# Hybrid block: windowed attention and gated recurrent heads between two norms

A Trainium2 kernel in raw Bass, and a series of changes to it. Each change is traced through the code, then its result is given.

The kernel walks four sequence tiles of 512 tokens, and in each tile the PE runs 34 weight tiles, 24 products each, from operands split into high and low parts. `between` slots the attention and recurrent-head matmuls among those products at fixed pairs of `w` and `m`, while the scalar, vector and Pool engines run loops over steps with the same numbers. The two PSUM banks of `turn_b` are shared: `sum_b` and `att_o` are its first bank, `value_b` and `out_b` its second, and `turn` writes both. Order between engines comes mostly from `Count` semaphores, which start at `per_tile` and are waited for with `after(tile, i)`. DMAs bring in inputs, tables and weights and carry the finished rows out.

## The inputs

The reference program's inputs, by name, type and shape:

~~~text
x: float32 [1, 2048, 1024]
w_norm_pre: float32 [1, 1024]
w_in: float32 [1, 1024, 3328]
attn_sinks: float32 [1, 8]
hgrn_lb: float32 [2, 512]
hgrn_norm: float32 [1, 128]
w_out: float32 [1, 1024, 1024]
w_norm_post: float32 [1, 1024]
~~~

## The kernel

This version passes the check below. Parts that the changes do not touch are left out, as marked.

~~~python
import math
from contextlib import ExitStack
import numpy as np
import concourse.bass as bass
from concourse import mybir
FP32 = mybir.dt.float32
FP32R = mybir.dt.float32r
INT32 = mybir.dt.int32
ALU = mybir.AluOpType
ACT = mybir.ActivationFunctionType
AX = mybir.AxisListType
P = 128
SEQ, D_MODEL = 2048, 1024
N = 512
TILES = SEQ // N
KT = D_MODEL // P
CHUNK = 64
CHUNKS = N // CHUNK
PAIRS = N // P
HEADS = 4
QT = 4
EPS = 1e-6
NEG_INF = -1e30
SCALE = 0.125
ROPE_THETA = 10000.0
K_TILE, V_TILE = 0, 1
Q0, Z0 = 2, 2 + QT
H0 = Z0 + QT
OUT0 = H0 + 4 * HEADS
WT = OUT0 + KT
ROPE_TILES = [K_TILE] + [Q0 + j for j in range(QT)]
RAW_SLOTS = 4
SPLIT_SLOT = [s for r in (4, 4, 4, 4, 4, 4, 4, 3, 3) for s in range(r)]
SPLIT_SLOT = SPLIT_SLOT * (TILES - 1) + [w % 4 for w in range(WT)]
assert len(SPLIT_SLOT) == TILES * WT and OUT0 == 26
SCORES0 = Z0 + 2
PAIR0 = H0 + 3
XSQ = [s for s in range(PAIR0 + 3, OUT0) if (s - 1 - H0) % 4 != 0][:KT]
MIXA = {SCORES0 + CHUNKS + 4: (0, 1), SCORES0 + CHUNKS + 5: (2, 3)}
H_PARTS = {OUT0 + 1: (0, 1, 2), OUT0 + 2: (3, 4, 5), OUT0 + 3: (6, 7)}
XSUM = 2
V_TURN = SCORES0
LAST = [(b, k) for ks in (range(KT - 2), range(KT - 2, KT)) for b in (0, 1) for k in ks] + [(b, k) for b in (2, 3) for k in range(KT)]
def forget(h):
    return H0 + 4 * h
def query(h):
    return H0 + 4 * h + 1
def value(h):
    return H0 + 4 * h + 2
def gate(h):
    return H0 + 4 * h + 3
def out_step(h):
    return gate(h) + (4 if h < HEADS - 1 else 2)
def before(i):
    return next((j for j in range(i - 1, -1, -1) if SPLIT_SLOT[j] == SPLIT_SLOT[i]), None)
def split_at(s):
    return [w for w in (s + 2, s + 3) if w - s == (2 if w % WT in (0, 1, 2, 31, 32, 33) else 3)]
def splits(t, s):
    return [t * WT + w for w in split_at(s) if 2 < t * WT + w < FRESH]
LATE = 6
FRESH = WT + LATE
DVE_LOW = range(3, FRESH)
FIRST_SPLIT = 2
ENTRY = [(w, k - lag, part) for first, last in ((0, 4), (4, 6), (6, 8)) for w in (K_TILE, V_TILE)
         for k in range(first, last + 1) for lag, part in ((0, 0), (1, 1), (1, 2)) if first <= k - lag < last]
Y_POOL = (0, 2)
FILL = {1: 1, 2: 2}
class Count:
    def __init__(self, sem, per_tile):
        self.sem, self.per_tile = sem, per_tile
    def start(self, engine):
        engine.sem_inc(self.sem, self.per_tile)
    def after(self, tile, i):
        assert -self.per_tile <= i < self.per_tile
        return tile * self.per_tile + (self.per_tile + i + 1)
def hybrid_block(nc, x, x_rows, weights, cos, sin, vectors, w_post, squares, out, kept):
    ctx = ExitStack()
    with ctx:
        def sb(name, shape, dt=FP32):
            return ctx.enter_context(nc.sbuf_tensor(name, [P] + shape, dt))
        def sem(name):
            return ctx.enter_context(nc.semaphore(name))
# ... lines 83 to 132 left out
        bank = [ctx.enter_context(nc.psum_tensor(f"bank{i}", [P, N], FP32)) for i in range(4)]
        head_b = bank[3]
        score_b, turn_b = (ctx.enter_context(nc.psum_tensor(n, [P, 2, N], FP32)) for n in ("score_b", "turn_b"))
        sum_b, att_o, value_b, out_b = turn_b[:, 0, :], turn_b[:, 0, :], turn_b[:, 1, :], turn_b[:, 1, :]
        def acc(w):
            return bank[w % 4 if w <= query(0) else w % 3]
# ... lines 139 to 148 left out
        def count(name, per_tile):
            return Count(sem(name), per_tile)
# ... lines 151 to 157 left out
        f_ln, f_sig, f_log, f_exp = (count(n, HEADS) for n in ("f_ln", "f_sig", "f_log", "f_exp"))
        p_exp, p_turned, v_win_ready = count("p_exp", PAIRS), count("p_turned", PAIRS), count("v_win_ready", 1)
        kv_ready, o_squared, o_rstd = (count(n, HEADS) for n in ("kv_ready", "o_squared", "o_rstd"))
        mixa_hi, mixh_hi = count("mixa_hi", QT), count("mixh_hi", HEADS)
# ... lines 162 to 184 left out
        def loaded(sems, uses, tile, i, n=1):
            return (sems, tile * (16 * n * uses) + 16 * n * (i + 1))
        def wait_raw(engine, i):
            engine.wait_ge(w_loaded[i % RAW_SLOTS], 16 * (i // RAW_SLOTS + 1))
        def uses(slot, start, end):
            return SPLIT_SLOT[start:end].count(slot)
        def wait_saved(engine, i):
            slot = SPLIT_SLOT[i]
            engine.wait_ge(w_saved[slot], 32 * uses(slot, LATE, min(i, FRESH)))
# ... lines 194 to 207 left out
        def state_pairs(t):
            return PAIRS if t + 1 < TILES else PAIRS - 1
        def chunk(c, n=1):
            return slice(c * CHUNK, (c + n) * CHUNK)
        def by_pair(ap):
            return ap.rearrange("p (q n) -> p q n", q=PAIRS)
        def pair(p):
            return slice(p * P, (p + 1) * P)
# ... lines 216 to 245 left out
            def load_tables(t):
                sp.wait_ge(roped.sem, roped.after(t - 1, -1))
                sp.dma_start(cos_t[:, :], cos[bass.ts(t, P), :]).then_inc(tables_loaded, 16)
                sp.dma_start(sin_t[:, :], sin[bass.ts(t, P), :]).then_inc(tables_loaded, 16)
# ... lines 250 to 261 left out
            def load_half(w, half):
                k = slice(half * KT // 2, (half + 1) * KT // 2)
                sp.dma_start(w_raw[:, w, k, :], weights[w * P:(w + 1) * P, half * KT // 2 * P:(half + 1) * KT // 2 * P].rearrange(
                    "p (k m) -> p k m", m=P)).then_inc(w_half[w] if half == 0 else w_loaded[w], 16)
            def load_first_x(k):
                sp.dma_start(x_in[:, k:k + 2, :], x[0:P, k * N:(k + 2) * N].rearrange("p (k n) -> p k n", n=N)).then_inc(x_quarter[k // 2], 16)
# ... lines 268 to 305 left out
        def _(pe):
            for c in (tile_done, x_summed, y_done, values_turned, scored, turned, weighed, kv_turned, a_done, u_done, o_done, o_summed):
                c.start(pe)
            def sum_x(tile):
                pe.wait_ge(y_read.sem, y_read.after(tile, -4))
                pe.wait_ge(x_added.sem, x_added.after(tile, KT - 2))
                pe.matmul(sum_b, ones, x_acc[:, :], start=True, stop=True).then_inc(x_summed.sem, 1)
            def products(t, w, m, last):
                k, part = m // 3, m % 3
                s = SPLIT_SLOT[t * WT + w]
                stationary, moving = ((w_hi, h_hi), (w_lo, h_hi), (w_hi, h_lo))[part]
                mm = pe.matmul(acc(w)[:, :], stationary[:, s, k, :], moving[:, k, :],
                               start=(m == 0), stop=(m == 3 * KT - 1), skip_group_check=True)
                if last:
                    mm.then_inc(tile_done.sem, 1)
            def out_product(t, half, k, b, part):
                w = OUT0 + 4 * half + k // 2
                mix, weight = ((mix_hi, w_hi), (mix_lo, w_hi), (mix_hi, w_lo))[part]
                mm = pe.matmul(y_bank[half][b][:, :], mix[:, k, b * P:(b + 1) * P],
                               weight[:, SPLIT_SLOT[t * WT + w], (k % 2) * 4:(k % 2) * 4 + 4, :].rearrange("p a m -> p (a m)"),
                               start=(k == 0 and part == 0), stop=(k == KT - 1 and part == 2), skip_group_check=True)
                if k == KT - 1 and part == 2:
                    mm.then_inc(y_done.sem, 1)
                return mm
            def scores(t, q):
                if q == 0:
                    pe.wait_ge(roped.sem, roped.after(t, QT))
                    pe.wait_ge(y_read.sem, y_read.after(t, -1))
                else:
                    pe.wait_ge(m_sub.sem, m_sub.after(t, q - 1))
                for h in range(HEADS):
                    if gate(h) + 1 == SCORES0 + 2 * q:
                        pe.wait_ge(kv_ready.sem, kv_ready.after(t, h))
                for odd in range(2):
                    for hp in range(2):
                        for g in range(2):
                            half = slice(64 * g, 64 * g + 64)
                            mm = pe.matmul(score_b[:, g, pair(2 * odd + hp)],
                                           queries[half, hp, 2 * q + odd, :, :].rearrange("p j n -> p (j n)"),
                                           k_slots[half, q:q + PAIRS + odd + 1:PAIRS + odd, :], start=True, stop=True)
                mm.then_inc(scored.sem, 1)
            def turn(t, q):
                pe.wait_ge(gated.sem, gated.after(t, q - 1))
                pe.wait_ge(p_normed.sem, p_normed.after(t, q))
                if q == 0:
                    pe.wait_ge(v_win_ready.sem, v_win_ready.after(t, 0))
                for b in range(8):
                    for j in range(2):
                        half = slice(64 * j, 64 * j + 64)
                        mm = pe.transpose(turn_b[:, j, chunk(b)], probs[half, b, :], ident[half, half])
                mm.then_inc(turned.sem, 1)
            def weigh(t, q):
                pe.wait_ge(p_turned.sem, p_turned.after(t, q))
                for odd in range(2):
                    for g in range(2):
                        i = 4 * g + 2 * odd
                        mm = pe.matmul(att_o[64 * g:64 * g + 64, 2 * P * odd:2 * P * (odd + 1)], v_win[:, 2 * q + odd, 64 * g:64 * g + 64],
                                       probs_t[:, i:i + 2, :].rearrange("p h n -> p (h n)"), start=True, stop=True)
                mm.then_inc(weighed.sem, 1)
            def turn_values(t):
                pe.wait_ge(tile_read.sem, tile_read.after(t, V_TILE))
                pe.wait_ge(y_read.sem, y_read.after(t, -2))
                for p in range(PAIRS):
                    mm = pe.transpose(value_b[:, pair(p)], v_t[:, pair(p)], ident)
                mm.then_inc(values_turned.sem, 1)
            def head_scores(t, h):
                pe.wait_ge(k_mid_done.sem, k_mid_done.after(t, h))
                pe.wait_ge(tile_read.sem, tile_read.after(t, value(h)))
                pe.wait_ge(m_sub.sem, m_sub.after(t, PAIRS - 1 if gate(h) >= SCORES0 + CHUNKS else (gate(h) - SCORES0) // 2))
                pe.wait_ge(o_rstd.sem, o_rstd.after(t, h - 2))
                for a, src in enumerate((k_mid, v_r)):
                    for p in range(PAIRS):
                        for j in range(2):
                            half = slice(64 * j, 64 * j + 64)
                            mm = pe.transpose(score_b[:, j, chunk(PAIRS * a + p)], src[half, pair(p)], ident[half, half])
                mm.then_inc(kv_turned.sem, 1)
                if t + 1 < TILES or h == 0:
                    pe.wait_ge(carried.sem, carried.after(t, h - 1))
                else:
                    pe.wait_ge(state_done.sem, state_done.after(t, h - 1))
                for p in range(PAIRS):
                    mm = pe.matmul(head_b[:, pair(p)], k_mid[:, pair(p)], q_mid[h % 2][:, pair(p)], start=True, stop=True)
                mm.then_inc(a_done.sem, 1)
            def head_states(t, h):
                pe.wait_ge(kv_ready.sem, kv_ready.after(t, h))
                pe.wait_ge(a_masked.sem, a_masked.after(t, h))
                for p in range(state_pairs(t)):
                    mm = pe.matmul(head_b[:, pair(p)], kv_tok[:, 0, pair(p)], kv_tok[:, 1, pair(p)], start=True, stop=True)
                mm.then_inc(u_done.sem, 1)
            def head_out(t, h):
                pe.wait_ge(state_done.sem, state_done.after(t, h))
                pe.wait_ge(o_gated.sem, o_gated.after(t, h - 1))
                for p in range(PAIRS):
                    empty = t == 0 and p == 0
                    mm = pe.matmul(out_b[:, pair(p)], kv_tok[:, 1, pair(p)], a_t[:, pair(p)],
                                   start=True, stop=empty, skip_group_check=True)
                    if not empty:
                        mm = pe.matmul(out_b[:, pair(p)], read_state[:, p, :], q_mid[h % 2][:, pair(p)],
                                       start=False, stop=True, skip_group_check=True)
                mm.then_inc(o_done.sem, 1)
            def head_sum(t, h):
                pe.wait_ge(o_low.sem, o_low.after(t, h))
                pe.matmul(score_b[:, 1, :], ones_r[:, :], o_sq_hi, start=True, stop=False, skip_group_check=True)
                pe.matmul(score_b[:, 1, :], ones_r[:, :], o_sq_lo, start=False, stop=True,
                          skip_group_check=True).then_inc(o_summed.sem, 1)
            def between(t, w, m):
                q, odd = divmod(w - SCORES0, 2)
                if w == XSUM and m == (0 if t else 16):
                    pe.wait_ge(stored[1], 32)
                    sum_x(t)
                if w == V_TURN and m == 4:
                    turn_values(t)
                if m == 4 and not odd:
                    if 0 <= q < PAIRS:
                        scores(t, q)
                    if 1 <= q <= PAIRS:
                        turn(t, q - 1)
                if w == out_step(0) and m == 12:
                    weigh(t, PAIRS - 1)
                for h in range(HEADS):
                    if w == out_step(h) and m == (12 if h < HEADS - 1 else 16):
                        head_out(t, h)
                    if w == gate(h) and m == 12:
                        head_scores(t, h)
                    if h and w == gate(h) + 1 and m == 16:
                        head_states(t, h)
                    if w == out_step(h) + 1 and m == (16 if h < HEADS - 1 else 18):
                        head_sum(t, h)
                if m == 20 and not odd and 1 <= q < PAIRS:
                    weigh(t, q - 1)
                if w == gate(0) + 1 and m == 20:
                    head_states(t, 0)
            pe.wait_ge(dve_setup, 1)
            for i in range(6):
                pe.matmul(head_b[:, 0:P], ones, ones, start=True, stop=True)
            for t in range(TILES):
                if t == 0:
                    for w, k, part in ENTRY:
                        if k == 0 and part == 0:
                            pe.wait_ge(y_read.sem, y_read.after(0, (2, 3)[w] - 8))
                            pe.wait_ge(hi_half[w], 1)
                        if k == 0 and part == 1:
                            pe.wait_ge(lo_half[w], 1)
                        if k == KT // 2 and part == 0:
                            pe.wait_ge(hi_split.sem, hi_split.after(0, w))
                        if k == KT // 2 and part == 1:
                            wait_split(pe, 0, w)
                        if w == K_TILE and part == 0:
                            for i in range(FILL.get(k, 0)):
                                pe.matmul(head_b[:, 0:P], ones, ones, start=True, stop=True)
                        if part == 0:
                            pe.wait_ge(h_hi_done.sem, h_hi_done.after(0, k))
                        if part == 2:
                            pe.wait_ge(h_lo_done.sem, h_lo_done.after(0, k))
                        products(t, w, 3 * k + part, 3 * k + part == 3 * KT - 1)
                for w in range(0 if t else V_TILE + 1, OUT0):
                    wait_split(pe, t, w)
                    if w < 4:
                        pe.wait_ge(y_read.sem, y_read.after(t, (2, 3, 1, 7)[w] - 8))
                    else:
                        pe.wait_ge(tile_read.sem, tile_read.after(t, w - (4 if w <= query(0) + 3 else 3)))
                    for m in range(3 * KT):
                        if w == 0 and m % 3 == 0:
                            pe.wait_ge(h_lo_done.sem, h_lo_done.after(t, m // 3))
                        between(t, w, m)
                        products(t, w, m, m == 3 * KT - 1)
                pe.wait_ge(mixa_lo.sem, mixa_lo.after(t, QT - 1))
# ... lines 473 to 507 left out
        def _(act):
            for c in (hi_split, swapped, gate_ln, gate_sig, f_ln, f_sig, f_log, f_exp, p_exp, p_turned, v_win_ready, kv_ready,
                      o_squared, o_rstd, mixa_hi, mixh_hi, x_squared, h_hi_done, y_squared, x_rstd, y_rstd, act_step):
                c.start(act)
# ... lines 512 to 515 left out
            def then(tile, instruction):
                instruction.then_inc(act_step.sem, 1)
                act.wait_ge(act_step.sem, act_step.after(tile, links[0]))
                links[0] += 1
            def split_hi(i):
                wait_slot(act, i)
                wait_saved(act, i)
                wait_raw(act, i)
                act.activation(w_hi[:, SPLIT_SLOT[i], :, :], w_raw[:, i % RAW_SLOTS, :, :], ACT.Copy).then_inc(hi_split.sem, 1)
            def log1p_exp(tile, src, dst):
                then(tile, act.activation(dst, src, ACT.Abs))
                then(tile, act.activation(dst, dst, ACT.Exp, scale=-1.0))
                return act.activation(dst, dst, ACT.Ln, bias=1.0)
            def gate_first(t, i):
                act.wait_ge(tile_read.sem, tile_read.after(t, Z0 + i if i < QT else gate(i - QT)))
                act.wait_ge(gate_done.sem, gate_done.after(t, i - 1))
                log1p_exp(t, g_b[:, :], g_a[:, :]).then_inc(gate_ln.sem, 1)
            def gate_second(t, i):
                act.wait_ge(gate_arg.sem, gate_arg.after(t, i))
                act.activation(g_a[:, :], g_a[:, :], ACT.Exp).then_inc(gate_sig.sem, 1)
            def exp_scores(t, q):
                act.wait_ge(m_sub.sem, m_sub.after(t, q))
                act.activation(sink_d[:, :], sink_d[:, :], ACT.Exp, scale=SCALE)
                act.activation(probs[:, :, :], probs[:, :, :], ACT.Exp, scale=SCALE).then_inc(p_exp.sem, 1)
            def rstd(tile, src, dst, width, bias=eps[:, :]):
                then(tile, act.activation(dst, src, ACT.Ln, scale=1.0 / width, bias=bias))
                return act.activation(dst, dst, ACT.Exp, scale=-0.5)
# ... lines 543 to 548 left out
            def round_h(tile, k):
                act.activation(h_hi[:, k, :], x_in[:, k, :], ACT.Copy, scale=w_pre[:, k:k + 1]).then_inc(h_hi_done.sem, 1)
            def square_y(t, half, b):
                i = 4 * half + b
                act.wait_ge(y_done.sem, y_done.after(t, i))
                act.wait_ge(y_squared.sem, y_squared.after(t, i - 1))
                act.activation(f_c[:, :], y_bank[half][b][:, :], ACT.Square, accum_out=y_sq[:, i:i + 1]).then_inc(y_squared.sem, 1)
            act.wait_ge(vec_loaded, 16)
            act.wait_ge(x_head, 16)
            def first_hi(w, half):
                k = slice(half * KT // 2, (half + 1) * KT // 2)
                act.wait_ge(w_half[w] if half == 0 else w_loaded[w], 16)
                act.activation(w_hi[:, w, k, :], w_raw[:, w, k, :], ACT.Copy).then_inc(hi_half[w] if half == 0 else hi_split.sem, 1)
# ... lines 562 to 578 left out
            for t in range(TILES):
                links[0] = 0
                for s in range(WT):
                    q, odd = divmod(s - SCORES0, 2)
                    h, kind = divmod(s - 1 - H0, 4) if H0 < s <= OUT0 else (0, None)
                    z = s - 1 - Z0 if 0 <= s - 1 - Z0 < QT else None
# ... lines 585 to 592 left out
                    if s - 1 in ROPE_TILES:
# ... lines 594 to 600 left out
                        copy.then_inc(swapped.sem, 1)
                    if z is not None:
                        gate_first(t, z)
                    if kind == 0:
                        act.wait_ge(tile_read.sem, tile_read.after(t, forget(h)))
                        log1p_exp(t, f_b[:, :], f_a[:, :]).then_inc(f_ln.sem, 1)
                    if not odd and 1 <= q <= PAIRS:
                        act.wait_ge(turned.sem, turned.after(t, q - 1))
                        act.activation(probs_t[:, :, :].rearrange("p b (j n) -> p j b n", j=2),
                                       turn_b[:, :, :].rearrange("p j (b n) -> p j b n", b=8), ACT.Copy).then_inc(p_turned.sem, 1)
                    if kind == 1:
                        act.wait_ge(f_scan.sem, f_scan.after(t, h))
                        act.activation(f_b[:, :], f_c[:, :], ACT.Exp, scale=-1.0)
                        act.activation(to_mid[:, h % 2, :], g_mid[:, :], ACT.Exp)
                        act.activation(to_end[:, h % 2, :], by_pair(f_c[:, :])[:, :, P - 1], ACT.Exp)
                        act.activation(f_d[:, :], f_c[:, :], ACT.Exp).then_inc(f_exp.sem, 1)
                    if kind == 3:
                        gate_first(t, QT + h)
                    for head in range(HEADS):
                        if s == gate(head):
                            act.wait_ge(kv_turned.sem, kv_turned.after(t, head))
                            act.activation(kv_tok[:, :, :].rearrange("p a (b j n) -> p j (a b) n", j=2, n=CHUNK),
                                           score_b[:, :, :].rearrange("p j (b n) -> p j b n", n=CHUNK), ACT.Copy).then_inc(kv_ready.sem, 1)
                    if z is not None:
                        gate_second(t, z)
                    if kind == 0:
                        act.wait_ge(f_arg.sem, f_arg.after(t, h))
                        act.activation(f_a[:, :], f_a[:, :], ACT.Exp).then_inc(f_sig.sem, 1)
                    if kind == 3:
                        gate_second(t, QT + h)
                    for head in range(HEADS):
                        if s == out_step(head) + 2:
                            act.wait_ge(head_mixed.sem, head_mixed.after(t, head))
                            act.activation(mix_hi[:, QT + head, :], h_mix[:, :], ACT.Copy).then_inc(mixh_hi.sem, 1)
                    for i in splits(t, s) if s > K_TILE + 1 or s + t == 0 else ():
                        split_hi(i)
                    if not odd and 0 <= q < PAIRS:
                        exp_scores(t, q)
                    if kind == 0:
                        act.wait_ge(f_gate.sem, f_gate.after(t, h))
                        act.activation(f_b[:, :], f_b[:, :], ACT.Ln).then_inc(f_log.sem, 1)
                    for head in range(HEADS):
                        if s == out_step(head):
                            act.wait_ge(o_done.sem, o_done.after(t, head))
                            act.activation(o_sq_hi, out_b, ACT.Square)
                            act.activation(o_sq[:, :], out_b, ACT.Square).then_inc(o_squared.sem, 1)
                        if s == out_step(head) + 1:
                            act.wait_ge(o_summed.sem, o_summed.after(t, head))
                            rstd(t, score_b[:, 1, :], o_scale[:, :], P).then_inc(o_rstd.sem, 1)
                    if s == V_TURN + 1:
                        turned_v = by_pair(value_b)
                        act.wait_ge(values_turned.sem, values_turned.after(t, 0))
                        act.activation(v_win[0:64, 0::2, :], turned_v[0:64, :, :], ACT.Copy)
                        act.activation(v_win[64:128, 2::2, :], turned_v[64:128, 0:PAIRS - 1, :], ACT.Copy)
                        act.activation(v_win[:, 1::2, :], turned_v, ACT.Copy).then_inc(v_win_ready.sem, 1)
                    for j in MIXA.get(s, ()):
                        act.wait_ge(gated.sem, gated.after(t, PAIRS - 1))
                        act.activation(mix_hi[:, j, :], q_gate[:, QT + j, :], ACT.Copy).then_inc(mixa_hi.sem, 1)
                    if s in XSQ and t + 1 < TILES:
                        square_x(t + 1, XSQ.index(s))
                    if s == OUT0 + 4:
                        for b in range(4):
                            square_y(t, 0, b)
                for b in range(4):
                    square_y(t, 1, b)
                    if b == 0:
                        act.wait_ge(y_biased.sem, y_biased.after(t, 0))
                    act.wait_ge(y_squared.sem, y_squared.after(t, 4 + b))
                    rstd(t, y_sq[:, 4 + b:5 + b], y_scale[:, b:b + 1], D_MODEL, y_bias[:, b:b + 1]).then_inc(y_rstd.sem, 1)
                if t + 1 < TILES:
                    for i in splits(t + 1, 0):
                        split_hi(i)
                    for b, cols in ((0, (0, 1)), (1, (0, 1)), (2, (0, 1)), (3, (0,)), (3, (1,))):
                        pieces = sum(2 - (i in Y_POOL) for i in range(b)) + cols[-1] + 1 - (b in Y_POOL)
                        act.wait_ge(finished.sem, finished.after(t, pieces - 1))
                        if b in Y_POOL:
                            act.wait_ge(finished_pool.sem, finished_pool.after(t, b // 2))
                        act.dma_start(out[bass.ds(t * N + b * P, P), cols[0] * N:(cols[-1] + 1) * N].rearrange("p (h n) -> p h n", n=N),
                                      q_gate[:, 2 * b + cols[0]:2 * b + cols[-1] + 1, :]).then_inc(stored[b // 2], 16)
            assert links[0] == act_step.per_tile, links[0]
        @block.vector
        def _(dve):
            for c in (tile_read, roped, gate_arg, f_gate, f_scan, a_masked, state_done, carried, o_gated,
                      head_mixed, m_sub, gated, p_normed, k_mid_done, gate_done, f_arg, f_d_scaled, h_lo_done, y_read, y_biased, finished, dve_step):
                c.start(dve)
            links = [0]
            def then(tile, instruction):
                instruction.then_inc(dve_step.sem, 1)
                dve.wait_ge(dve_step.sem, dve_step.after(tile, links[0]))
                links[0] += 1
            def low_h(tile, k):
                dve.wait_ge(h_hi_done.sem, h_hi_done.after(tile, k))
                dve.scalar_tensor_tensor(h_lo[:, k, :], x_in[:, k, :], w_pre[:, k:k + 1], h_hi[:, k, :],
                                         ALU.mult, ALU.subtract).then_inc(h_lo_done.sem, 1)
# ... lines 695 to 743 left out
            def per_chunk(ap):
                return ap.rearrange("p (c n) -> p c n", n=CHUNK)
# ... lines 746 to 764 left out
            def gate_scale(t, w, i):
                dve.wait_ge(tile_done.sem, tile_done.after(t, w))
                dve.wait_ge(gate_done.sem, gate_done.after(t, i - 1))
                dve.tensor_tensor(g_b[:, :], acc(w)[:, :], x_scale[:, :], ALU.mult).then_inc(tile_read.sem, 1)
            def gate_first(t, i):
                dve.wait_ge(gate_ln.sem, gate_ln.after(t, i))
                dve.scalar_tensor_tensor(g_a[:, :], g_b[:, :], 0.0, g_a[:, :], ALU.min, ALU.subtract).then_inc(gate_arg.sem, 1)
            def gate_second(t, i, dst):
                dve.wait_ge(gate_sig.sem, gate_sig.after(t, i))
                if i < QT:
                    dve.tensor_tensor(dst, g_b[:, :], g_a[:, :], ALU.mult).then_inc(gate_done.sem, 1)
                else:
                    dve.scalar_tensor_tensor(dst, g_b[:, :], w_head, g_a[:, :], ALU.mult, ALU.mult).then_inc(gate_done.sem, 1)
# ... lines 778 to 783 left out
            def carry_head(t, h):
                start = to_mid[:, h % 2, 0:1]
                dve.wait_ge(turned.sem, turned.after(t, PAIRS - 1))
                dve.wait_ge(u_done.sem, u_done.after(t, h))
                then(t, dve.scalar_tensor_tensor(pair_state[:, 0, :], carry[:, h, :], start, head_b[:, pair(0)], ALU.mult, ALU.add))
                for p in range(1, PAIRS):
                    step = to_next[:, p - 1:p]
                    if p < state_pairs(t):
                        follows = dve.scalar_tensor_tensor(pair_state[:, p, :], pair_state[:, p - 1, :], step, head_b[:, pair(p)],
                                                           ALU.mult, ALU.add)
                    last = dve.tensor_scalar(read_state[:, p, :], pair_state[:, p - 1, :], step, None, ALU.mult)
                    if p == PAIRS - 1:
                        last.then_inc(state_done.sem, 1)
                    if p < state_pairs(t):
                        then(t, follows)
                if t + 1 < TILES:
                    dve.tensor_scalar(carry[:, h, :], pair_state[:, PAIRS - 1, :], to_end[:, h % 2, PAIRS - 1:], None, ALU.mult).then_inc(carried.sem, 1)
# ... lines 801 to 805 left out
            def mix_head(t, h):
                dve.wait_ge(o_rstd.sem, o_rstd.after(t, h))
                dve.wait_ge(o_gated.sem, o_gated.after(t, h))
                dve.tensor_tensor(h_mix[:, :], h_mix[:, :], o_scale[:, :], ALU.mult).then_inc(head_mixed.sem, 1)
# ... lines 810 to 838 left out
            def copy_y(t, half, b):
                dve.wait_ge(y_squared.sem, y_squared.after(t, 4 * half + b))
                dve.tensor_tensor(q_gate[:, 2 * b + half, :], y_bank[half][b][:, :], w_post_t[:, half, :], ALU.mult).then_inc(y_read.sem, 1)
            for t in range(TILES):
                links[0] = 0
                for s in range(WT):
                    q, odd = divmod(s - SCORES0, 2)
                    h_of, kind = divmod(s - 1 - H0, 4) if H0 < s <= OUT0 else (0, None)
                    if kind == 3:
# ... lines 848 to 852 left out
                    if kind == 3:
                        gate_scale(t, gate(h_of), QT + h_of)
                    if kind == 0:
                        dve.wait_ge(tile_done.sem, tile_done.after(t, forget(h_of)))
                        dve.wait_ge(k_mid_done.sem, k_mid_done.after(t, h_of - 1))
                        dve.wait_ge(roped.sem, roped.after(t, QT))
                        dve.tensor_tensor(f_b[:, :], acc(forget(h_of))[:, :], x_scale[:, :], ALU.mult).then_inc(tile_read.sem, 1)
                    if s - 1 == V_TILE:
                        dve.wait_ge(tile_done.sem, tile_done.after(t, V_TILE))
                        dve.tensor_tensor(v_t[:, :], acc(V_TILE)[:, :], x_scale[:, :], ALU.mult).then_inc(tile_read.sem, 1)
                    for h in range(HEADS):
                        if s == out_step(h) + 1:
                            gate_head(t, h)
                        if s == out_step(h) + 2:
                            mix_head(t, h)
                            if h == HEADS - 1:
                                dve.wait_ge(mixh_hi.sem, mixh_hi.after(t, h))
                                dve.tensor_tensor(mix_lo[:, KT - 1, :], h_mix[:, :], mix_hi[:, KT - 1, :], ALU.subtract).then_inc(mixh_lo.sem, 1)
                    if kind == 2:
                        dve.wait_ge(tile_done.sem, tile_done.after(t, query(h_of)))
                        dve.wait_ge(o_done.sem, o_done.after(t, h_of - 2))
                        dve.wait_ge(f_d_scaled.sem, f_d_scaled.after(t, h_of))
                        dve.tensor_tensor(q_mid[h_of % 2][:, :], acc(query(h_of))[:, :], f_d[:, :], ALU.mult).then_inc(tile_read.sem, 1)
                        dve.wait_ge(head_mixed.sem, head_mixed.after(t, h_of - 2))
                        dve.wait_ge(tile_done.sem, tile_done.after(t, value(h_of)))
                        dve.tensor_tensor(v_r[:, :], acc(value(h_of))[:, :], x_scale[:, :], ALU.mult).then_inc(tile_read.sem, 1)
                        then(t, dve.tensor_tensor(to_next[:, :], to_end[:, h_of % 2, 0:PAIRS - 1], to_mid[:, h_of % 2, 1:], ALU.mult))
                    for k in H_PARTS.get(s, ()) if t + 1 < TILES else ():
                        low_h(t + 1, k)
                    if not odd and 0 <= q < PAIRS:
                        softmax_first(t, q)
                    if odd and 0 <= q < PAIRS:
                        softmax_sums(t, q)
                    if 0 <= s - 1 - Z0 < QT:
                        gate_first(t, s - 1 - Z0)
                    if kind == 0:
                        dve.wait_ge(f_ln.sem, f_ln.after(t, h_of))
                        dve.scalar_tensor_tensor(f_a[:, :], f_b[:, :], 0.0, f_a[:, :], ALU.min, ALU.subtract).then_inc(f_arg.sem, 1)
                    if s == SCORES0 + 2 * PAIRS + 2:
                        q = PAIRS
                    if odd and 1 <= q < PAIRS or s == SCORES0 + 2 * PAIRS + 2:
                        gates = q_gate[:, QT:, pair(q - 1)].rearrange("p j (c n) -> p j c n", c=2)
                        dve.wait_ge(weighed.sem, weighed.after(t, q - 1))
                        if q == 1:
                            dve.wait_ge(gate_done.sem, gate_done.after(t, QT - 1))
                        dve.tensor_tensor(gates, att_o.rearrange("p (c j n) -> p j c n", c=2, j=QT), gates,
                                          ALU.mult).then_inc(gated.sem, 1)
                    for h in range(HEADS):
                        if s == out_step(h) - 1 and h < HEADS - 1:
                            carry_head(t, h)
                    if kind == 1:
                        dve.wait_ge(f_exp.sem, f_exp.after(t, h_of))
                        dve.wait_ge(a_done.sem, a_done.after(t, h_of - 1))
                        dve.tensor_tensor(k_mid[:, :], f_a[:, :], f_b[:, :], ALU.mult).then_inc(k_mid_done.sem, 1)
                        dve.tensor_tensor(f_d[:, :], f_d[:, :], x_scale[:, :], ALU.mult).then_inc(f_d_scaled.sem, 1)
                    if kind == 3:
                        gate_first(t, QT + h_of)
                    if 0 <= s - 1 - Z0 < QT:
                        dve.wait_ge(stored[1], t * 48 + 32)
                        gate_second(t, s - 1 - Z0, q_gate[:, s - 1 - Z0 + QT, :])
                    if kind == 0:
                        dve.wait_ge(f_sig.sem, f_sig.after(t, h_of))
                        then(t, dve.tensor_scalar(f_b[:, :], f_a[:, :], lb_rest[:, h_of:h_of + 1], lb[:, h_of:h_of + 1],
                                                  ALU.mult, ALU.add))
                        dve.tensor_scalar(f_a[:, :], f_b[:, :], -1.0, 1.0, ALU.mult, ALU.add).then_inc(f_gate.sem, 1)
                    if kind == 3:
                        gate_second(t, QT + h_of, z_r[:, :])
                        if h_of == HEADS - 1:
                            carry_head(t, h_of)
                    if s == SCORES0 + 2 * PAIRS + 2:
                        dve.tensor_copy(k_t[:, 0, PAIRS, :], k_t[:, 1, PAIRS - 1, :])
                        dve.tensor_copy(v_win[64:128, 0, :], v_win[64:128, CHUNKS - 1, :])
                    if kind == 0:
                        dve.wait_ge(f_log.sem, f_log.after(t, h_of))
                        then(t, dve.tensor_tensor_scan(f_c[:, :], reset[:, :], f_b[:, :], 0.0, ALU.mult, ALU.add))
                        then(t, dve.tensor_copy(g_mid[:, :], by_pair(f_c[:, :])[:, :, CHUNK - 1]))
                        dve.tensor_tensor(by_pair(f_c[:, :]), by_pair(f_c[:, :]), g_mid[:, :].unsqueeze(2).broadcast_to([P, PAIRS, P]),
                                          ALU.subtract).then_inc(f_scan.sem, 1)
                    for i in splits(t, s):
                        if i in DVE_LOW:
                            split_lo(i)
                    if s == OUT0 + 4:
                        for b in range(4):
                            copy_y(t, 0, b)
                        dve.tensor_scalar(y_bias[:, :], y_sq[:, 0:4], 1.0 / D_MODEL, EPS, ALU.mult, ALU.add).then_inc(y_biased.sem, 1)
                for b in range(4):
                    copy_y(t, 1, b)
                    if b == 0:
                        dve.wait_ge(res_loaded, t * 32 + 32)
                    dve.wait_ge(y_rstd.sem, y_rstd.after(t, b))
                    dve.wait_ge(y_read.sem, y_read.after(t, 4 + b))
                    for half in range(b in Y_POOL, 2):
                        y = q_gate[:, 2 * b + half, :]
                        dve.scalar_tensor_tensor(y, y, y_scale[:, b:b + 1], x_in[:, 2 * b + half, :], ALU.mult, ALU.add).then_inc(finished.sem, 1)
            assert links[0] == dve_step.per_tile - HEADS, links[0]
        @block.gpsimd
        def _(pool):
            for c in (lo_split, o_low, mixa_lo, mixh_lo, x_added,
                      y_scaled, finished_pool):
                c.start(pool)
            def split_lo(i):
                pool.wait_ge(hi_split.sem, hi_split.after(0, 0) + i)
                if i in (DVE_LOW.start, DVE_LOW.stop):
                    pool.wait_ge(lo_split.sem, lo_split.after(0, 0) + i - 1)
                s = SPLIT_SLOT[i]
                pool.tensor_tensor(w_lo[:, s, :, :], w_raw[:, i % RAW_SLOTS, :, :], w_hi[:, s, :, :], ALU.subtract).then_inc(lo_split.sem, 1)
            def add_x(tile, k):
                pool.wait_ge(x_squared.sem, x_squared.after(tile, k))
                pool.wait_ge(x_added.sem, x_added.after(tile, k - 2))
                pool.tensor_tensor(x_acc[:, :], x_acc[:, :], x_sq[:, :], ALU.add).then_inc(x_added.sem, 1)
# ... lines 963 to 968 left out
            for t in range(TILES):
                for s in range(WT):
                    q, odd = divmod(s - SCORES0, 2)
                    h_of, kind = divmod(s - 1 - H0, 4) if H0 < s <= OUT0 else (0, None)
                    for h in range(HEADS):
                        if s == out_step(h) + 1:
                            pool.wait_ge(o_squared.sem, o_squared.after(t, h))
                            pool.tensor_tensor(o_sq_lo, o_sq[:, :], o_sq_hi, ALU.subtract).then_inc(o_low.sem, 1)
# ... lines 977 to 981 left out
                    for h in range(HEADS):
                        if s == out_step(h) + 3 and h < HEADS - 1:
                            pool.wait_ge(mixh_hi.sem, mixh_hi.after(t, h))
                            pool.tensor_tensor(mix_lo[:, QT + h, :], h_mix[:, :], mix_hi[:, QT + h, :],
                                               ALU.subtract).then_inc(mixh_lo.sem, 1)
                    for i in splits(t, s):
                        if i not in DVE_LOW:
                            split_lo(i)
                pool.wait_ge(y_read.sem, y_read.after(t, 3))
# ... lines 991 to 1018 left out
def kernel(x, w_norm_pre, w_in, attn_sinks, hgrn_lb, hgrn_norm, w_out, w_norm_post):
# ... lines 1020 to 1038 left out
    aps = [nc.dram_tensor(name, a.shape, FP32, kind="ExternalInput").ap() for name, a in arrays.items()]
    out = nc.dram_tensor("out", (SEQ, D_MODEL), FP32, kind="ExternalOutput").ap()
    kept = [nc.dram_tensor(f"kept_{part}", (WT * P, KT * P), FP32, kind="Internal").ap() for part in ("hi", "lo")]
# ... lines 1042 to 1045 left out
~~~

## The check

Each version is built for the chip and then run in the instruction-level simulator with its race detector on. The run must end, and the outputs must be finite and agree with the reference within bounds. A version can fail by a data race (a PSUM bank conflict among them), a semaphore race, a deadlock, NaN or inf, wrong values, a read of memory that it has not written, or a refusal by the build. The simulator fills memory that was never written with NaN and refuses most reads of bytes that still belong to an earlier tile.

## Change 1, to the kernel above

This one passes the check and is taken as given; a later change starts from it.

~~~diff
--- before.py
+++ after.py
@@ -39,7 +39,7 @@
 MIXA = {SCORES0 + CHUNKS + 4: (0, 1), SCORES0 + CHUNKS + 5: (2, 3)}
 H_PARTS = {OUT0 + 1: (0, 1, 2), OUT0 + 2: (3, 4, 5), OUT0 + 3: (6, 7)}
 XSUM = 2
-V_TURN = SCORES0
+V_TURN = 4
 LAST = [(b, k) for ks in (range(KT - 2), range(KT - 2, KT)) for b in (0, 1) for k in ks] + [(b, k) for b in (2, 3) for k in range(KT)]
 def forget(h):
     return H0 + 4 * h
@@ -356,6 +356,8 @@
                 mm.then_inc(turned.sem, 1)
             def weigh(t, q):
                 pe.wait_ge(p_turned.sem, p_turned.after(t, q))
+                if q == 0:
+                    pe.wait_ge(v_win_ready.sem, v_win_ready.after(t, 0))
                 for odd in range(2):
                     for g in range(2):
                         i = 4 * g + 2 * odd
@@ -413,15 +415,13 @@
                 if w == XSUM and m == (0 if t else 16):
                     pe.wait_ge(stored[1], 32)
                     sum_x(t)
-                if w == V_TURN and m == 4:
+                if w == V_TURN and m == 12:
                     turn_values(t)
                 if m == 4 and not odd:
                     if 0 <= q < PAIRS:
                         scores(t, q)
                     if 1 <= q <= PAIRS:
                         turn(t, q - 1)
-                if w == out_step(0) and m == 12:
-                    weigh(t, PAIRS - 1)
                 for h in range(HEADS):
                     if w == out_step(h) and m == (12 if h < HEADS - 1 else 16):
                         head_out(t, h)
@@ -431,7 +431,7 @@
                         head_states(t, h)
                     if w == out_step(h) + 1 and m == (16 if h < HEADS - 1 else 18):
                         head_sum(t, h)
-                if m == 20 and not odd and 1 <= q < PAIRS:
+                if m == 20 and not odd and 1 <= q <= PAIRS:
                     weigh(t, q - 1)
                 if w == gate(0) + 1 and m == 20:
                     head_states(t, 0)
@@ -888,9 +888,7 @@
                     if kind == 0:
                         dve.wait_ge(f_ln.sem, f_ln.after(t, h_of))
                         dve.scalar_tensor_tensor(f_a[:, :], f_b[:, :], 0.0, f_a[:, :], ALU.min, ALU.subtract).then_inc(f_arg.sem, 1)
-                    if s == SCORES0 + 2 * PAIRS + 2:
-                        q = PAIRS
-                    if odd and 1 <= q < PAIRS or s == SCORES0 + 2 * PAIRS + 2:
+                    if odd and 1 <= q <= PAIRS:
                         gates = q_gate[:, QT:, pair(q - 1)].rearrange("p j (c n) -> p j c n", c=2)
                         dve.wait_ge(weighed.sem, weighed.after(t, q - 1))
                         if q == 1:
@@ -919,7 +917,7 @@
                         gate_second(t, QT + h_of, z_r[:, :])
                         if h_of == HEADS - 1:
                             carry_head(t, h_of)
-                    if s == SCORES0 + 2 * PAIRS + 2:
+                    if odd and q == PAIRS:
                         dve.tensor_copy(k_t[:, 0, PAIRS, :], k_t[:, 1, PAIRS - 1, :])
                         dve.tensor_copy(v_win[64:128, 0, :], v_win[64:128, CHUNKS - 1, :])
                     if kind == 0:
~~~

## Change 2, on top of change 1

This one passes the check and is taken as given; a later change starts from it.

~~~diff
--- before.py
+++ after.py
@@ -347,8 +347,6 @@
             def turn(t, q):
                 pe.wait_ge(gated.sem, gated.after(t, q - 1))
                 pe.wait_ge(p_normed.sem, p_normed.after(t, q))
-                if q == 0:
-                    pe.wait_ge(v_win_ready.sem, v_win_ready.after(t, 0))
                 for b in range(8):
                     for j in range(2):
                         half = slice(64 * j, 64 * j + 64)
~~~

## Change 3, on top of change 2

~~~diff
--- before.py
+++ after.py
@@ -354,8 +354,6 @@
                 mm.then_inc(turned.sem, 1)
             def weigh(t, q):
                 pe.wait_ge(p_turned.sem, p_turned.after(t, q))
-                if q == 0:
-                    pe.wait_ge(v_win_ready.sem, v_win_ready.after(t, 0))
                 for odd in range(2):
                     for g in range(2):
                         i = 4 * g + 2 * odd
@@ -413,13 +411,15 @@
                 if w == XSUM and m == (0 if t else 16):
                     pe.wait_ge(stored[1], 32)
                     sum_x(t)
-                if w == V_TURN and m == 12:
+                if w == V_TURN and m == 4:
                     turn_values(t)
                 if m == 4 and not odd:
                     if 0 <= q < PAIRS:
                         scores(t, q)
                     if 1 <= q <= PAIRS:
                         turn(t, q - 1)
+                if w == out_step(0) and m == 12:
+                    weigh(t, PAIRS - 1)
                 for h in range(HEADS):
                     if w == out_step(h) and m == (12 if h < HEADS - 1 else 16):
                         head_out(t, h)
@@ -429,7 +429,7 @@
                         head_states(t, h)
                     if w == out_step(h) + 1 and m == (16 if h < HEADS - 1 else 18):
                         head_sum(t, h)
-                if m == 20 and not odd and 1 <= q <= PAIRS:
+                if m == 20 and not odd and 1 <= q < PAIRS:
                     weigh(t, q - 1)
                 if w == gate(0) + 1 and m == 20:
                     head_states(t, 0)
~~~

The change removes the `v_win_ready` wait from `weigh`, runs `turn_values` at `m == 4`, and returns the last `weigh` to `w == out_step(0)`, `m == 12`. Two things are to be checked: whether `p_turned` orders the copies into `v_win` before `weigh(t, 0)` reads them, and whether the vector engine's wait on `weighed` at step 17 can be met without a cycle.

`weigh(t, 0)` at w = 10, `m == 20` waits for `p_turned.after(t, 0)`. The scalar engine raises it with the copy into `probs_t` at step 10. With `V_TURN = 4` the three copies into `v_win` stand at step 5 of the same queue, and that queue is strict FIFO, so the count implies that `v_win` is complete. `turn_values` at `m == 4` keeps its waits for `tile_read.after(t, V_TILE)` and `y_read.after(t, -2)`, which vector step 2 and the previous tile supply.

At step 17 the vector engine waits for `weighed.after(t, 3)`, and `weigh(t, 3)` stands at w = 17, `m == 12`. To get there the PE needs `tile_read.after(t, 14)`, raised at vector step 15, and `p_turned.after(t, 3)`, raised at scalar step 16 after `turn(t, 3)` at w = 16. Ahead of its `weighed` wait the vector engine needs `tile_done` for weight tiles 15 and 16, both finished before w = 17 begins.

No edge runs from vector step 17 back to that weigh, so the wait is met. The copy out of `v_win[64:128, CHUNKS - 1, :]` comes behind it in the same step, after the last read by `weigh`.

Verdict: it passes the check.

Result: the version passed the check.

## Change 4, to the kernel above

~~~diff
--- before.py
+++ after.py
@@ -356,6 +356,8 @@
                 mm.then_inc(turned.sem, 1)
             def weigh(t, q):
                 pe.wait_ge(p_turned.sem, p_turned.after(t, q))
+                if q == 0:
+                    pe.wait_ge(v_win_ready.sem, v_win_ready.after(t, 0))
                 for odd in range(2):
                     for g in range(2):
                         i = 4 * g + 2 * odd
@@ -647,7 +649,7 @@
                         if s == out_step(head) + 1:
                             act.wait_ge(o_summed.sem, o_summed.after(t, head))
                             rstd(t, score_b[:, 1, :], o_scale[:, :], P).then_inc(o_rstd.sem, 1)
-                    if s == V_TURN + 1:
+                    if s == V_TURN:
                         turned_v = by_pair(value_b)
                         act.wait_ge(values_turned.sem, values_turned.after(t, 0))
                         act.activation(v_win[0:64, 0::2, :], turned_v[0:64, :, :], ACT.Copy)
~~~

The change adds a wait on `v_win_ready` to `weigh` for the first pair, and moves the scalar engine's copies from `value_b` into `v_win` from step `V_TURN + 1` to step `V_TURN`. Two things are to be checked: whether `values_turned` can arrive without work that the scalar engine issues after that wait, and whether the copies overwrite `v_win` only after the previous tile's last reads of it.

`turn_values(t)` is the first call that `between` makes at w = 8, `m == 4`, ahead of `scores(t, 0)`. It waits for `tile_read.after(t, V_TILE)`, raised at vector step 2, and for `y_read.after(t, -2)`, a count of the previous tile. To enter w = 8 the PE needs `tile_read.after(t, 4)` and weight 8, whose split, made only in tile 0, `split_at` places at step 5. On the scalar side the copies close step 8, behind `exp_scores(t, 0)`, which waits for `m_sub.after(t, 0)`. None of this needs scalar work from after the copies, so `values_turned` arrives.

The previous tile reads `v_win` in `weigh` up to w = 17 and in the vector copy from `v_win[64:128, CHUNKS - 1, :]` at step 18. `values_turned.after(t, 0)` comes from PE instructions later than that `weigh`, and matmuls complete in program order. Those instructions also waited for the `tile_read` of vector step 2 in tile t, which follows step 18 of tile t - 1 in a FIFO queue. Both reads are over.

The new wait in `weigh` asks for `v_win_ready.after(t, 0)`, the count that `turn(t, 0)` has already passed at w = 10.

Verdict: it passes the check.

Result: the version passed the check.

## Change 5, on top of change 4

~~~diff
--- before.py
+++ after.py
@@ -39,7 +39,7 @@
 MIXA = {SCORES0 + CHUNKS + 4: (0, 1), SCORES0 + CHUNKS + 5: (2, 3)}
 H_PARTS = {OUT0 + 1: (0, 1, 2), OUT0 + 2: (3, 4, 5), OUT0 + 3: (6, 7)}
 XSUM = 2
-V_TURN = SCORES0
+V_TURN = 4
 LAST = [(b, k) for ks in (range(KT - 2), range(KT - 2, KT)) for b in (0, 1) for k in ks] + [(b, k) for b in (2, 3) for k in range(KT)]
 def forget(h):
     return H0 + 4 * h
@@ -356,8 +356,6 @@
                 mm.then_inc(turned.sem, 1)
             def weigh(t, q):
                 pe.wait_ge(p_turned.sem, p_turned.after(t, q))
-                if q == 0:
-                    pe.wait_ge(v_win_ready.sem, v_win_ready.after(t, 0))
                 for odd in range(2):
                     for g in range(2):
                         i = 4 * g + 2 * odd
~~~

The change sets `V_TURN` to 4, which moves both `turn_values` and the copies into `v_win` to step 4, and removes the `v_win_ready` wait from `weigh`. Two things are to be checked: whether the scalar engine's wait on `values_turned` at step 4 can be met without its own later work, and whether `v_win` is complete before `weigh(t, 0)` reads it.

`turn_values(t)` now stands at w = 4, `m == 4`, and the scalar engine waits for `values_turned` at the end of step 4. To reach the call the PE needs weight 4, whose split, made only in tiles 0 and 1, `split_at` places at step 1, `tile_read.after(t, 0)`, and `y_read` counts from the previous tile. `sum_x` at w = 2 needs `x_added`; in tiles after the first its squares were issued in the `XSQ` steps 16 to 25 of the tile before. The call itself waits for `tile_read.after(t, V_TILE)`, raised at vector step 2 after `tile_done.after(t, V_TILE)`. These belong to steps before 4, so the wait is met.

`turn(t, 0)` at w = 10, `m == 4` waits for `v_win_ready.after(t, 0)`, raised by the last of the three copies. `weigh(t, 0)` stands at `m == 20` of the same w, behind that wait in the PE's program, so it reads a complete `v_win`.

The earlier copies do not overwrite live data. The previous tile's vector copy out of `v_win` at step 18 precedes vector step 2 of this tile in a FIFO queue, and its `weigh` calls precede `turn_values` on the PE.

Verdict: it passes the check.

Result: the version passed the check.
